# A change to a kernel

A Trainium2 kernel in Tile. Each change is traced through the code before it is run; then its result is given, and at the end why.

## The inputs

From the reference program:

~~~python
D_MODEL = 1024
BATCH = 1
SEQ = 2048
DEPTH = 1
GRID_W = 64
F32 = jnp.float32
EPS = 1e-6
HY_WIDTH = D_MODEL // 4
NA_HEAD_DIM = 64
NA_WIDTH = D_MODEL // 2
NA_HEADS = NA_WIDTH // NA_HEAD_DIM
POOL_WIDTH = D_MODEL // 4
POOL_WINDOWS = (2, 4, 8, 16)
POOL_GROUPS = len(POOL_WINDOWS)
POOL_GROUP_DIM = POOL_WIDTH // POOL_GROUPS
IN_WIDTH = 3 * HY_WIDTH + 3 * NA_WIDTH + POOL_WIDTH
SHORT_CONV = 3
FILTER_EMB = 33
FILTER_BANDS = (FILTER_EMB - 1) // 2
FILTER_HIDDEN = 64
DECAY_FAST = 0.3
DECAY_SLOW = 1.5
DECAY_TARGET = 1e-2
NA_KH_MAX = 8
NA_KW = 16
N_EXPERTS = 16
EC_CAPACITY = 2
EXPERT_FF = 2 * D_MODEL
kernel_name = 'hybrid_hyena_natten_pool_ecmoe_encoder'
_drawn_inputs = setup_inputs
def setup_inputs(seed: int = 0) -> dict:
    key = jax.random.key(seed)
    ks = jax.random.split(key, 24)
    n = lambda k, s, sc: jax.random.normal(k, s, F32) * sc
    gain = lambda k, s: 1.0 + 0.02 * jax.random.normal(k, s, F32)
    L_ = DEPTH
    return {
        'x': jax.random.normal(ks[0], (BATCH, SEQ, D_MODEL), F32),
        'norm1_g': gain(ks[1], (L_, D_MODEL)),
        'w_in': n(ks[2], (L_, D_MODEL, IN_WIDTH), D_MODEL ** -0.5),
        'hy_short_w': n(ks[3], (L_, SHORT_CONV, 3 * HY_WIDTH), SHORT_CONV ** -0.5),
        'hy_short_b': n(ks[4], (L_, 3 * HY_WIDTH), 0.02),
        'hy_f_w1': n(ks[5], (L_, FILTER_EMB, FILTER_HIDDEN), FILTER_EMB ** -0.5),
        'hy_f_b1': n(ks[6], (L_, FILTER_HIDDEN), 0.02),
        'hy_f_w2': n(ks[7], (L_, FILTER_HIDDEN, FILTER_HIDDEN), FILTER_HIDDEN ** -0.5),
        'hy_f_b2': n(ks[8], (L_, FILTER_HIDDEN), 0.02),
        'hy_f_wout': n(ks[9], (L_, FILTER_HIDDEN, 2 * HY_WIDTH), FILTER_HIDDEN ** -0.5),
        'hy_f_freq': gain(ks[10], (L_, FILTER_HIDDEN)),
        'hy_skip': n(ks[11], (L_, HY_WIDTH), 1.0),
        'na_rpb': n(ks[12], (L_, NA_HEADS, 2 * NA_KH_MAX - 1, 2 * NA_KW - 1), 0.02),
        'pool_w': n(ks[13], (L_, POOL_GROUPS, POOL_GROUP_DIM, POOL_GROUP_DIM), POOL_GROUP_DIM ** -0.5),
        'pool_scale': 1.0 + 0.1 * jax.random.normal(ks[14], (L_, POOL_WIDTH), F32),
        'mix_norm_g': gain(ks[15], (L_, D_MODEL)),
        'w_out': n(ks[16], (L_, D_MODEL, D_MODEL), D_MODEL ** -0.5),
        'norm2_g': gain(ks[17], (L_, D_MODEL)),
        'w_router': n(ks[18], (L_, D_MODEL, N_EXPERTS), D_MODEL ** -0.5),
        'w_gate': n(ks[19], (L_, N_EXPERTS, D_MODEL, EXPERT_FF), D_MODEL ** -0.5),
        'w_up': n(ks[20], (L_, N_EXPERTS, D_MODEL, EXPERT_FF), D_MODEL ** -0.5),
        'w_down': n(ks[21], (L_, N_EXPERTS, EXPERT_FF, D_MODEL), EXPERT_FF ** -0.5),
        'final_g': gain(ks[22], (D_MODEL,)),
    }
def setup_inputs(seed=0):
    import zlib
    import numpy as np
    out = dict(_drawn_inputs(seed))
    spreads = {}
    factors = {'hy_short_b': 3.504,
     'hy_f_b1': 3.81,
     'hy_f_b2': 3.735,
     'hy_f_freq': 4.953,
     'na_rpb': 4.748,
     'mix_norm_g': 3.292,
     'norm2_g': 4.972,
     'final_g': 2.827}
    for name, (base, spread) in spreads.items():
        noise = np.random.default_rng([zlib.crc32(name.encode()), seed]).standard_normal(out[name].shape)
        drawn = base * np.exp(spread * noise) if base else spread * noise
        out[name] = __import__('jax').numpy.asarray(drawn.astype(out[name].dtype))
    for name, factor in factors.items():
        out[name] = (out[name] * factor).astype(out[name].dtype)
    return out
~~~

## The kernel

This version passes the check below. Parts that the changes do not touch are left out, as marked.

~~~python
import contextlib
import itertools
import math
import numpy as np
import concourse.bass as bass
import concourse.tile as tile
from concourse import mybir
F = mybir.dt.float32
R = mybir.dt.float32r
BF = mybir.dt.bfloat16
I32 = mybir.dt.int32
U32 = mybir.dt.uint32
AF = mybir.ActivationFunctionType
OP = mybir.AluOpType
AX = mybir.AxisListType
PSUM = bass.MemoryType.PSUM
DRAM = bass.MemoryType.DRAM
L = 2048
D = 1024
EPS = 1e-6
NE = 16
CAP = 256
FF = 2048
BIG = 1.0e30
DIGITS = (4, 4, 4, 3)
MAGIC = 12582912.0
TWO_PI_BELOW = 6.283185
F1, F2, H1, HZ, HY = 0,0,0,0,0
def _parts(m):
    m = np.ascontiguousarray(m).astype(np.float32)
    h = ((m.view(np.uint32) + np.uint32(0x800)) & np.uint32(0xFFFFF000)).view(np.float32)
    return h, m - h
def _consts():
    c = {}
    c["ident"] = np.eye(128, dtype=np.float32)
    n1 = np.arange(128)
    n2 = np.arange(16)
    n = 16 * n1[:, None] + n2[None, :]
    j = np.arange(64)
    fwd = np.zeros((128, 16, 2, 64, 2))
    inv = np.zeros((64, 2, 16, 2, 128))
    for a in range(2):
        k1 = 2 * j + a
        th = 2.0 * np.pi * ((n[:, :, None] * k1[None, None, :]) % 4096) / 4096.0
        fwd[:, :, a, :, 0] = np.cos(th)
        fwd[:, :, a, :, 1] = -np.sin(th)
        tt = np.transpose(th, (2, 1, 0))
        inv[:, 0, :, a, :] = np.cos(tt) * (2.0 / 4096.0)
        inv[:, 1, :, a, :] = -np.sin(tt) * (2.0 / 4096.0)
    alt = 1.0 - 2.0 * (n1 % 2)
    fwd[:, :, 0, 0, 1] = alt[:, None]
    inv[0, 1, :, 0, :] = alt[None, :] * (2.0 / 4096.0)
    c["dft_f"] = np.stack(_parts(fwd.reshape(128, 16, 2, 128)), axis=2)
    c["dft_g"] = np.ascontiguousarray(fwd.reshape(128, 16, 2, 128)).astype(np.float32)
    c["dft_i"] = np.ascontiguousarray(inv.reshape(128, 16, 2, 128)).astype(np.float32)
    k2 = np.arange(16)
    ph = 2.0 * np.pi * ((n2[:, None] * k2[None, :]) % 16) / 16.0
    cs, sn = np.cos(ph), np.sin(ph)
    ph32 = 2.0 * np.pi * ((n2[:, None] * (1 + 2 * k2[None, :])) % 32) / 32.0
    c32, s32 = np.cos(ph32), np.sin(ph32)
    z = np.zeros((4, 2, 16, 2, 4, 16))
    iv = np.zeros((2, 4, 16, 4, 2, 16))
    for s in range(4):
        z[s, 0, :, 0, s, :] = cs
        z[s, 1, :, 0, s, :] = sn
        z[s, 0, :, 1, s, :] = -sn
        z[s, 1, :, 1, s, :] = cs
        iv[0, s, :, s, 0, :] = cs.T
        iv[1, s, :, s, 0, :] = -sn.T
        iv[0, s, :, s, 1, :] = sn.T
        iv[1, s, :, s, 1, :] = cs.T
    z0, iv0 = z.copy(), iv.copy()
    z0[0] = 0.0
# ... lines 74 to 108 left out
    edge = np.zeros((128, 2, 16), f32)
    for g, w in enumerate((2, 4, 8, 16)):
        rows = slice((g % 2) * 64, (g % 2) * 64 + 64)
        wr[rows, g // 2] = 1.0 / w
        for q in range(16):
            tt = q if q < 8 else L - 16 + q
            cnt = min(L, tt + w // 2) - max(0, tt - w // 2)
            edge[rows, g // 2, q] = f32(1.0) / f32(cnt)
    c["pool_e"] = np.concatenate([wr, edge.reshape(128, 32)], axis=1)
    p = np.arange(128)
    c["same_e"] = (p[:, None] % 16 == p[None, :] % 16).astype(f32)
    c["prev_e"] = ((p[:, None] % 16 == p[None, :] % 16) & (p[:, None] // 16 < p[None, :] // 16)).astype(f32)
    jt = np.array([[q * 4.0 ** (n - 1 - k) * 2.0 ** (-9 * ph) for q in range(4)]
                   for ph, n in enumerate(DIGITS) for k in range(n)], f32)
    c["search"] = np.tile(jt.reshape(1, -1), (128, 1))
    c["iota"] = np.tile(np.arange(256, dtype=f32)[None], (128, 1))
# ... lines 125 to 129 left out
def _layouts(a):
    f = np.zeros((128, 451), np.float32)
    f[0:33, 0:64] = a["hy_f_w1"][0]
    for h in range(2):
        r = slice(h * 64, h * 64 + 64)
        f[r, 64 + h * 64:128 + h * 64] = a["hy_f_w2"][0]
        f[r, 192:448] = a["hy_f_wout"][0][:, h * 256:h * 256 + 256]
        for q, n in enumerate(("hy_f_b1", "hy_f_b2", "hy_f_freq")):
            f[r, 448 + q] = a[n][0]
    g = np.zeros((128, 258), np.float32)
# ... lines 140 to 148 left out
    return {"par_f": f, "par_p": g, "par_h": h, "rpb_r": np.ascontiguousarray(rpb).reshape(120, 31)}
def _bc(ap, n, rows=128):
    return bass.AP(tensor=ap.tensor, offset=ap.offset, ap=[[0, rows], [1, n]])
class Trunk:
    def __init__(self, tc, i, o, c):
        self.tc, self.nc, self.i, self.o, self.c = tc, tc.nc, i, o, c
        self.n = 0
    def name(self, s):
        self.n += 1
        return f"{s}_{self.n}"
    def sb(self, pool, shape, tag, dt=F, bufs=None):
        kw = {} if bufs is None else {"bufs": bufs}
        return pool.tile(list(shape), dt, tag=tag, name=self.name(tag), **kw)
    def bank(self, tag, shape=(128, 512)):
        pool, bufs = self.psb[tag]
        return pool.tile(list(shape), F, tag=tag, name=self.name(tag), bufs=bufs)
    def rms(self, pool, ss, n, w):
        a = self.sb(pool, [128, w], f"rms_a{w}", bufs=2)
        self.nc.gpsimd.tensor_scalar(a, ss, 1.0 / n, EPS, op0=OP.mult, op1=OP.add)
        r = self.sb(pool, [128, w], f"rms_r{w}", bufs=2)
        self.nc.gpsimd.tensor_tensor(r, a, self.mhalf[:, 0:w], op=OP.pow)
        self.mark = self.nc.cur_bb.bb.instructions[-1]
        return r
    def split(self, hi, lo, src):
        self.nc.scalar.activation(hi, src, AF.Copy)
        self.nc.vector.tensor_tensor(lo, src, hi.bitcast(F), op=OP.subtract)
    def mm3(self, out, lh, ll, rh, rl, start, stop):
        mm = self.nc.tensor.matmul
        mm(out, lhsT=lh, rhs=rh, start=start, stop=False)
        mm(out, lhsT=lh, rhs=rl, start=False, stop=False)
        mm(out, lhsT=ll, rhs=rh, start=False, stop=stop)
    def prep(self, pool, early, chunk, out):
        nc = self.nc
        x = self.i["x"].rearrange("b s d -> (b s) d")
        th = self.sb(pool, [128, 8, 512], "hT_h", R, bufs=2)
        tl = self.sb(pool, [128, 8, 512], "hT_l", R, bufs=2)
        out[chunk] = th, tl
        for t in range(4):
            xt = self.sb(early, [128, D], "x0", bufs=4)
            nc.sync.dma_start(xt, x[(chunk * 4 + t) * 128:(chunk * 4 + t + 1) * 128])
            if chunk + t == 0:
                nc.sync.dma_start(self.g1, _bc(self.i["norm1_g"], D))
            sq = self.sb(pool, [128, D], "e2", BF, bufs=4)
            ss = self.sb(pool, [128, 1], "ss1", bufs=3)
            nc.scalar.activation(sq, xt, AF.Square, accum_out=ss)
            rs = self.rms(pool, ss, D, 1)
            nc.vector.scalar_tensor_tensor(xt, xt, rs, self.g1, op0=OP.mult, op1=OP.mult)
            for q in range(2):
                pt = self.bank("tp")
                for d in range(4):
                    dd = q * 4 + d
                    nc.tensor.transpose(pt[:, d * 128:(d + 1) * 128], xt[:, dd * 128:(dd + 1) * 128], self.ident)
                pv = pt.rearrange("p (d t) -> p d t", d=4)
                self.split(th[:, q * 4:q * 4 + 4, t * 128:(t + 1) * 128],
                           tl[:, q * 4:q * 4 + 4, t * 128:(t + 1) * 128], pv)
            yield
    def proj(self, pool, early):
        nc, i = self.nc, self.i
        w_in = i["w_in"][0].rearrange("(c p) n -> p c n", p=128)
        self.g1 = self.sb(early, [128, D], "g1", bufs=1)
        ht = {}
        for _ in self.prep(pool, early, 0, ht):
            pass
        groups = ((1, 2), (0, 9), (7, 8), (5, 6), (3, 4))
        for half, group in itertools.product(range(2), groups):
            if 3 in group:
                rows = slice(half * 16, half * 16 + 16)
                for k, (c0, k0, nk) in enumerate(self.CB):
                    nc.gpsimd.dma_start(self.Vc[k][rows], self.Vd.rearrange("(r c) n -> r c n", c=64)[rows, k0:k0 + nk])
            w = {}
            for s in group:
                wh, wl = [], []
                for q in range(2):
                    raw = self.sb(pool, [128, 4, 256], "w1_r", bufs=2)
                    nc.sync.dma_start(raw, w_in[:, q * 4:q * 4 + 4, s * 256:(s + 1) * 256])
                    h = self.sb(pool, [128, 4, 256], "w1_h", R, bufs=4)
                    l = self.sb(pool, [128, 4, 256], "w1_l", R, bufs=4)
                    self.split(h, l, raw)
                    wh += [h[:, d] for d in range(4)]
                    wl += [l[:, d] for d in range(4)]
                w[s] = wh, wl
            for ch in range(2):
                chunk = half * 2 + ch
                ahead = None
                if group == groups[-1] and chunk == 1 or group == groups[0] and ch == 0:
                    ahead = self.prep(pool, early, chunk + 1, ht)
                for s, m in itertools.product(group, range(2)):
                    if ahead:
                        next(ahead)
                    self.slab(pool, s, m, chunk, *w[s], *ht[chunk])
                    yield half, s
    def slab(self, pool, s, m, chunk, wh, wl, hh, hl):
        nc = self.nc
        pt = self.bank("mm")
        if s in (7, 8):
            for t2 in range(2):
                sl = slice((m * 2 + t2) * 128, (m * 2 + t2 + 1) * 128)
                for d in range(8):
                    self.mm3(pt[:, t2 * 256:(t2 + 1) * 256], hh[:, d, sl], hl[:, d, sl],
                             wh[d], wl[d], d == 0, d == 7)
            ev = self.sb(pool, [128, 2, 256], "e2", bufs=4)
            nc.scalar.activation(ev, pt.rearrange("p (a b) -> p a b", a=2), AF.Copy)
            t0 = (chunk * 4 + m * 2) * 128
            dst = self.Vd[t0:t0 + 256, (s - 7) * 256:(s - 6) * 256]
            nc.scalar.dma_start(dst.rearrange("(a p) n -> p a n", p=128), ev)
            return
        for d in range(8):
            self.mm3(pt, wh[d][:, m * 128:(m + 1) * 128], wl[d][:, m * 128:(m + 1) * 128],
                     hh[:, d, :], hl[:, d, :], d == 0, d == 7)
        tok = slice(chunk * 512, chunk * 512 + 512)
        if s in (3, 4):
            qh = self.sb(pool, [128, 4, 8, 16], "e2", R, bufs=4)
            ql = self.sb(pool, [128, 4, 8, 16], "e2", R, bufs=4)
            pv = pt.rearrange("p (r b c) -> p b r c", r=8, b=4)
            nc.scalar.activation(qh[:, 0:2], pv[:, 0:4:3], AF.Copy, scale=-0.125)
            nc.scalar.activation(qh[:, 2:4], pv[:, 1:3], AF.Copy, scale=-0.125)
            for k, b in enumerate(self.QB):
                nc.vector.scalar_tensor_tensor(ql[:, k], pv[:, b], -0.125, qh[:, k].bitcast(F),
                                               op0=OP.mult, op1=OP.subtract)
            r0 = (s - 3) * 256 + m * 128
            for eng, dst, src in ((nc.scalar, self.QHd, qh), (nc.gpsimd, self.QLd, ql)):
                eng.dma_start(dst[r0:r0 + 128, tok].bitcast(F), src.rearrange("p b r c -> p (b r c)").bitcast(F))
        elif s in (5, 6):
            kh = self.sb(pool, [128, 512], "e2", R, bufs=4)
            kl = self.sb(pool, [128, 512], "e2", R, bufs=4)
            self.split(kh, kl, pt)
            r0 = (s - 5) * 256 + m * 128
            nc.scalar.dma_start(self.KHd[r0:r0 + 128, tok].bitcast(F), kh.bitcast(F))
            nc.gpsimd.dma_start(self.KLd[r0:r0 + 128, tok].bitcast(F), kl.bitcast(F))
        else:
            ev = self.sb(pool, [128, 512], "e2", bufs=4)
            nc.scalar.activation(ev, pt, AF.Copy)
            r0 = (s if s < 3 else 3) * 256 + m * 128
            nc.scalar.dma_start(self.Ud[r0:r0 + 128, tok], ev)
    def filt(self, pool):
        nc, i, c = self.nc, self.i, self.c
        sb = lambda shape, tag, dt=F, bufs=1: self.sb(pool, shape, tag, dt, bufs)
        t2 = lambda shape=(128, 512), dt=F: sb(shape, "t2", dt, 8)
        t4 = lambda shape, dt=F: sb(shape, "t4", dt, 5)
        pf = sb([128, 451], "f_par")
        nc.gpsimd.dma_start(pf, c["par_f"])
        if HZ + HY + F2 < 3:
            nc.gpsimd.dma_start(self.d3, c["dft_3"])
        if HZ + HY + F2 > 0:
            nc.gpsimd.dma_start(self.d2.bitcast(F), c["dft_2"])
        w1, w2, wo = pf[0:33, 0:64], pf[:, 64:192], pf[:, 192:448]
# ... lines 295 to 297 left out
        def sine(out, src, b):
            u, k, r = t2(), t2(), t2()
            nc.vector.tensor_scalar(u, src, par[:, b:b + 1], par[:, 3:4], op0=OP.add, op1=OP.mult)
            nc.vector.tensor_scalar(k, u, MAGIC, None, op0=OP.add)
            nc.vector.scalar_tensor_tensor(r, k, MAGIC, u, op0=OP.subtract, op1=OP.subtract, reverse1=True)
            nc.scalar.activation(out, r, AF.Sin, scale=TWO_PI_BELOW)
        hid = sb([128, L], "f_hid")
        for b in range(4):
            fe = t4([33, 2, 512])
            nc.gpsimd.dma_start(fe, c["feat"][:, :, b * 512:(b + 1) * 512])
            p1 = self.bank("fl")
# ... lines 309 to 317 left out
        for q in range(8):
            n0 = 2 * q
            dec = t4([128, 2, 2, 256])
            nc.gpsimd.dma_start(dec, c["decay"][:, n0:n0 + 2])
            if F1:
                fm = sb([128, 2, 2, 2, 128], "f_dft", R, 2)
                nc.gpsimd.dma_start(fm.bitcast(F), c["dft_f"][:, n0:n0 + 2])
# ... lines 325 to 329 left out
                pf = self.bank("fl", (128, 2, 256))
                for e in range(2):
                    nc.tensor.matmul(pf[:, e, :], lhsT=hv[h * 64:h * 64 + 64, n0 + e, :], rhs=wo[h * 64:h * 64 + 64, :],
                                     start=True, stop=True)
                f = t2((128, 2, 256))
                nc.vector.tensor_tensor(f, pf, dec[:, :, h, :], op=OP.mult)
                fb.append(f)
            for a in range(2):
                eo, eh = t2((128, 2, 256), R), t2((128, 2, 256), R) if F1 else None
                nc.gpsimd.tensor_tensor(eo.bitcast(F), fb[0], fb[1], op=OP.subtract if a else OP.add)
                if F1:
                    self.split(eh, eo, eo.bitcast(F))
                pa = self.bank("tp", (128, 2, 256))
                for e in range(2):
                    if F1:
                        self.mm3(pa[:, e, :], fm[:, e, 0, a, :], fm[:, e, 1, a, :], eh[:, e, :], eo[:, e, :], True, True)
                    else:
                        nc.tensor.matmul(pa[:, e, :], lhsT=fm[:, e, a, :], rhs=eo[:, e, :].bitcast(F), start=True, stop=True)
                self.to_groups(t2((128, 2, 256)), self.Fd, a, n0, pa)
            yield
        for g4 in range(8):
            at, ah = t4([128, 4, 256], R), t4([128, 4, 256], R) if F2 else None
            nc.gpsimd.dma_start(at.bitcast(F), self.Fd[g4 * 4:g4 * 4 + 4].rearrange("g p n -> p g n"))
            if F2:
                self.split(ah, at, at.bitcast(F))
            ht = t4([128, 4, 256])
            for g2 in range(2):
                ph = self.bank("fl", (128, 2, 256))
                for e in range(2):
                    k, x = g2 * 2 + e, 0 if g4 + g2 + e else 2
                    if F2:
                        self.mm3(ph[:, e, :], self.d2[:, 0, x], self.d2[:, 1, x], ah[:, k, :], at[:, k, :], True, True)
                    else:
                        nc.tensor.matmul(ph[:, e, :], lhsT=self.d3[:, x], rhs=at[:, k, :].bitcast(F), start=True, stop=True)
                nc.scalar.activation(ht[:, g2 * 2:g2 * 2 + 2, :], ph, AF.Copy)
            nc.scalar.dma_start(self.Hd[g4 * 4:g4 * 4 + 4].rearrange("g p n -> p g n"), ht)
            yield
    def to_groups(self, ev, dst, a, n0, pa):
        self.nc.scalar.activation(ev, pa, AF.Copy)
        v = dst.rearrange("(a g) (r n) c -> a (g r) n c", a=2, n=16)
        self.nc.scalar.dma_start(v[a, :, n0:n0 + 2, :], ev)
    def hyena(self, pool):
        nc, i, c = self.nc, self.i, self.c
        sb = lambda shape, tag, dt=F, bufs=1: self.sb(pool, shape, tag, dt, bufs)
        t2 = lambda dt=F: sb([128, 2, 256], "t2", dt, 8)
        t4 = lambda shape, dt=F: sb(shape, "t4", dt, 5)
        ph = sb([128, 26], "hy_par")
        nc.gpsimd.dma_start(ph, c["par_h"])
        sw = ph[:, 0:18].rearrange("p (t k) -> p t k", k=3)
        sbias, skip = ph[:, 18:24], ph[:, 24:26]
        N = 1024
        def conv(t, y, part):
            u = t4([128, N + 2])
            a = part * N
            lo, hi = max(a - 1, 0), min(a + N + 1, L)
            if part == 0:
                nc.gpsimd.memset(u[:, 0:1], 0.0)
            else:
                nc.gpsimd.memset(u[:, N + 1:N + 2], 0.0)
            nc.gpsimd.dma_start(u[:, lo - a + 1:hi - a + 1], self.Ud[t * 128:(t + 1) * 128, lo:hi])
            nc.scalar.activation(y, u[:, 1:N + 1], AF.Identity, scale=sw[:, t, 1:2], bias=sbias[:, t:t + 1])
            nc.vector.scalar_tensor_tensor(y, u[:, 0:N], sw[:, t, 0:1], y, op0=OP.mult, op1=OP.add)
            nc.vector.scalar_tensor_tensor(y, u[:, 2:N + 2], sw[:, t, 2:3], y, op0=OP.mult, op1=OP.add)
        zs = [sb([128, L], f"hy_z{h}") for h in range(2)]
        for h in range(2):
            z = zs[h]
            for part in range(2):
                zp = z[:, part * N:part * N + N]
                x1 = t4([128, N])
                conv(2 + h, x1, part)
                conv(4 + h, zp, part)
                nc.gpsimd.tensor_tensor(zp, zp, x1, op=OP.mult)
                yield
        for q in range(8):
            n0 = 2 * q
            if H1:
                fm = sb([128, 2, 2, 2, 128], "f_dft", R, 2)
                nc.gpsimd.dma_start(fm.bitcast(F), c["dft_f"][:, n0:n0 + 2])
            else:
                fm = sb([128, 2, 2, 128], "f_dft", F, 2)
                nc.gpsimd.dma_start(fm, c["dft_g"][:, n0:n0 + 2])
            pt = self.bank("tp", (128, 2, 2, 128))
            for e in range(2):
                for h in range(2):
                    nc.tensor.transpose(pt[:, e, h, :], zs[h].rearrange("p (a b) -> p b a", b=16)[:, n0 + e, :], self.ident)
            if H1:
                zh, zl = t2(R), t2(R)
                self.split(zh, zl, pt.rearrange("p e h c -> p e (h c)"))
            else:
                zh = t2()
                nc.scalar.activation(zh, pt.rearrange("p e h c -> p e (h c)"), AF.Copy)
            for a in range(2):
                pa = self.bank("tp", (128, 2, 256))
                for e in range(2):
                    if H1:
                        self.mm3(pa[:, e, :], fm[:, e, 0, a, :], fm[:, e, 1, a, :], zh[:, e, :], zl[:, e, :], True, True)
                    else:
# ... lines 427 to 429 left out
        for g4 in range(8):
            gr = slice(g4 * 4, g4 * 4 + 4)
            at, ah = t4([128, 4, 256], R), t4([128, 4, 256], R) if HZ else None
            nc.gpsimd.dma_start(at.bitcast(F), self.Zd[gr].rearrange("g p n -> p g n"))
            if HZ:
                self.split(ah, at, at.bitcast(F))
            h1 = t4([128, 4, 256])
            h2 = t4([128, 4, 256])
            src = self.Hd[gr].rearrange("g p n -> p g n")
            nc.sync.dma_start(h1[0:64], src[0:64])
# ... lines 440 to 451 left out
            for g2 in range(2):
                gs = slice(g2 * 2, g2 * 2 + 2)
                first = [g4 * 4 + g2 * 2 + e == 0 for e in range(2)]
                pz = self.bank("fl", (128, 2, 256))
                for e in range(2):
                    k, x = g2 * 2 + e, 2 if first[e] else 0
                    if HZ:
                        self.mm3(pz[:, e, :], self.d2[:, 0, x], self.d2[:, 1, x], ah[:, k, :], at[:, k, :], True, True)
                    else:
                        nc.tensor.matmul(pz[:, e, :], lhsT=self.d3[:, x], rhs=at[:, k, :].bitcast(F), start=True, stop=True)
                y, y1, yh = t2(R), t2(), t2(R) if HY else None
                yf = y.bitcast(F)
                nc.vector.tensor_tensor(yf, pz, h1[:, gs], op=OP.mult)
                for q in range(2):
                    i0, o0 = slice(q * 64, q * 64 + 64), slice(64 - q * 64, 128 - q * 64)
                    nc.vector.tensor_tensor(y1[o0], pz[i0], h2[i0, gs], op=OP.mult)
                nc.vector.scalar_tensor_tensor(yf, y1, self.sign, yf, op0=OP.mult, op1=OP.add)
                if HY:
                    self.split(yh, y, yf)
                pb = self.bank("tp", (128, 2, 256))
                for e in range(2):
                    x = 3 if first[e] else 1
                    if HY:
                        self.mm3(pb[:, e, :], self.d2[:, 0, x], self.d2[:, 1, x], yh[:, e, :], y[:, e, :], True, True)
                    else:
# ... lines 477 to 489 left out
        for q in range(8):
            gi = sb([128, 2, 2, 128], "f_dft", F, 2)
            nc.gpsimd.dma_start(gi, c["dft_i"][:, q * 2:q * 2 + 2])
            bt = t4([128, 2, 2, 256])
            nc.gpsimd.dma_start(bt, bv[:, :, q * 2:q * 2 + 2, :])
            py = self.bank("fl", (128, 2, 2, 128))
# ... lines 496 to 509 left out
    def pooling(self, pool):
        nc, i, c = self.nc, self.i, self.c
        sb = lambda shape, tag, dt=F, bufs=1: self.sb(pool, shape, tag, dt, bufs)
        t4 = lambda shape: sb(shape, "po4", F, 3)
        pp_ = sb([128, 258], "po_par")
        nc.gpsimd.dma_start(pp_, c["par_p"])
# ... lines 516 to 521 left out
        N = 512
        W = N + 16
        add = lambda o, a, b: nc.vector.tensor_tensor(o, a, b, op=OP.add)
        for q in range(4):
            for h in range(2):
                u = t4([128, W])
                lo, hi = max(q * N - 8, 0), min(q * N + N + 8, L)
                if q == 0:
# ... lines 530 to 532 left out
                nc.gpsimd.dma_start(u[:, lo - q * N + 8:hi - q * N + 8], self.Ud[768 + h * 128:768 + (h + 1) * 128, lo:hi])
                a = t4([128, W])
                b = t4([128, W])
                add(a[:, 1:W], u[:, 0:W - 1], u[:, 1:W])
                if h == 0:
# ... lines 538 to 557 left out
    QB = (0, 3, 1, 2)
    CB = ((0, 0, 24), (16, 8, 32), (32, 24, 32), (48, 40, 24))
    RB = ((0, 0, 11), (8, 4, 15), (16, 12, 15), (24, 20, 12))
    def bias_tables(self, pool):
        nc = self.nc
        big = self.sb(pool, [128, 704], "t4", bufs=5)
        nc.gpsimd.memset(big, BIG)
        neg = self.sb(pool, [120, 31], "b_n")
# ... lines 566 to 568 left out
        cols = (((0, 9, 8, 0, 0, 1), (9, 7, 7, -1, 8, 0)), ((0, 16, 16, -1, 8, 0),), ((0, 9, 8, -1, 8, 0), (9, 7, 0, 0, 9, 1)))
        for k, cb in enumerate((0, 1, 3)):
            nk = self.CB[cb][2]
            nc.sync.dma_start(self.Cd[k].rearrange("q (x r) c -> (q x) (r c)", x=8), big[:, 0:15 * nk])
            yield
            for h in range(2):
                dst = self.Ce[k].rearrange("v q (x r) -> (v q x) r", x=4)[h * 512:h * 512 + 512]
                nc.sync.dma_start(dst.rearrange("(p x) r -> p x r", x=4),
                                  big[:, None, 0:22 * nk].to_broadcast([128, 4, 22 * nk]))
                yield
        for k, cb in enumerate((0, 1, 3)):
            nk = self.CB[cb][2]
            dst, src = self.Cd[k], self.Nd
            for q0, n, w, ws, d, ds in cols[k]:
                nc.sync.dma_start(
                    bass.AP(tensor=dst.tensor, offset=dst.offset + q0 * 120 * nk + w, ap=[[120 * nk + ws, n], [nk, 120], [1, 16]]),
                    bass.AP(tensor=src.tensor, offset=src.offset + d, ap=[[ds, n], [31, 120], [1, 16]]))
            yield
        for k, cb in enumerate((0, 1, 3)):
            nk = self.CB[cb][2]
            src = self.Cd[k]
            nc.sync.dma_start(self.Ce[k][:, :, 28 * nk:60 * nk],
                              bass.AP(tensor=src.tensor, offset=src.offset, ap=[[4 * nk, 8], [60 * nk, 32], [1, 32 * nk]]))
            yield
    def load_bias(self, tb, hg, rb, cb):
        k = (0, 1, 1, 2)[cb]
        row = 4 * self.CB[cb][2]
        src = self.Ce[k]
        parts = (((0, 4, 0, 1, 4, 0, 0, 11), (4, 4, 4, 0, 4, 1, 0, 15)), ((0, 4, 4, 0, 0, 1, 0, 15),), (),
                 ((5, 3, 5, 1, 7, 0, 3, 12),))[rb]
        for q0, n, v, vs, a, as_, d, nr in parts:
            self.nc.sync.dma_start(
                tb[q0 * 16:(q0 + n) * 16, d * row:(d + nr) * row],
                bass.AP(tensor=src.tensor, offset=src.offset + (v * 32 + hg) * 22 * row + a * row,
                        ap=[[vs * 32 * 22 * row + as_ * row, n], [44 * row, 16], [1, nr * row]]))
    def attention(self, kpool, get_pool):
        nc = self.nc
        kb = lambda shape, tag, dt=F, bufs=1: self.sb(kpool, shape, tag, dt, bufs)
        sb = lambda shape, tag, dt=F, bufs=1: self.sb(pool, shape, tag, dt, bufs)
        units = [(hg, rb, g) for hg in range(2) for rb in range(4) for g in range(2)]
        pool = None
# ... lines 610 to 613 left out
        def chunks_of(rb, wide):
            nkr, nkc = self.RB[rb][2], 32 if wide else 24
            rc = 5 if nkr == 15 and not wide else 4
            chunks = [(x, min(rc, nkr - x)) for x in range(0, nkr, rc)]
            full = sum(n == rc for x, n in chunks)
            parts = [(0, full, rc * nkc)]
            if full < len(chunks):
                parts.append((full, len(chunks), chunks[-1][1] * nkc))
            return chunks, parts
        def load(u):
            hg, rb, g = units[u]
            _, k0, nkr = self.RB[rb]
            src = lambda d, a, b: d[hg * 256:hg * 256 + 256].rearrange("(h p) t -> p h t", p=64)[:, :, a:b].bitcast(F)
            k = None
            if g == 0:
                k = kb([128, 4, 960], "at_k", R, 2)
                have = 0
                if rb:
                    _, p0, pn = self.RB[rb - 1]
                    have = (p0 + pn - k0) * 64
                    nc.gpsimd.tensor_copy(k[:, :, 0:have], keys[0][:, :, (k0 - p0) * 64:pn * 64])
                keys[0] = k
                for half, d in ((0, self.KHd), (1, self.KLd)):
                    nc.sync.dma_start(k[half * 64:half * 64 + 64, :, have:nkr * 64].bitcast(F),
                                      src(d, k0 * 64 + have, (k0 + nkr) * 64))
            q1 = kb([128, 4, 256], "at_q1", R, 2)
            q2 = low[u % 2]
# ... lines 641 to 643 left out
            for cb in (1,) if g else (0, 3):
                if rb == 0:
                    bias[cb] = kb([128, 60 * self.CB[cb][2]], f"at_t{cb}")
                self.load_bias(bias[cb], hg, rb, cb)
            return k, q1, q2
        def load_values(u):
            hg, rb, g = units[u]
            k0 = self.RB[rb][1]
            chunks, parts = chunks_of(rb, g)
            vs = []
            for cb in self.QB[g * 2:g * 2 + 2]:
                nkc = self.CB[cb][2]
                src = self.Vc[cb].rearrange("r c n -> (r c) n")[:, hg * 256:hg * 256 + 256]
                values = lambda t0, n, p: src[t0:t0 + n * p].rearrange("(i p) n -> p i n", p=p)
                if g:
                    if rb == 0:
                        wide[cb] = sb([128, 8, 256], f"at_vw{cb}")
                        nc.sync.dma_start(wide[cb], values(0, 8, 128))
                    v = wide[cb][:, k0 // 4:min(k0 // 4 + 4, 8)]
                else:
                    v = sb([128, 3, 256], "at_v", F, 2)
                    for ca, cz, rows in parts:
                        nc.sync.dma_start(v[0:rows, ca:cz, :], values((k0 + chunks[ca][0]) * nkc, cz - ca, rows))
                vs.append(v)
# ... lines 668 to 750 left out
        sb = lambda shape, tag, dt=F, bufs=1: self.sb(pool, shape, tag, dt, bufs)
# ... lines 752 to 773 left out
        sb = lambda shape, tag, dt=F, bufs=bufs: self.sb(pool, shape, tag, dt, bufs)
# ... lines 775 to 805 left out
        sb = lambda shape, tag, dt=F, bufs=1: self.sb(pool, shape, tag, dt, bufs)
# ... lines 807 to 891 left out
    def top_tokens(self, pool):
        nc = self.nc
        sb = lambda shape, tag, dt=F, bufs=1: self.sb(pool, shape, tag, dt, bufs)
        same, prev = self.masks
        jt = self.jt
        aff = self.pa[:, 0:256].bitcast(I32)
        def digits(ph):
            raw = sb([128, 256], "tk_raw", I32, 1)
            low = 30 - 2 * sum(DIGITS[:ph + 1])
            nc.vector.tensor_scalar(raw, aff, low, (1 << 2 * DIGITS[ph]) - 1, op0=OP.logical_shift_right, op1=OP.bitwise_and)
            yield
            d = sb([128, 256], "tk_d", BF, 2)
            nc.vector.tensor_scalar(d, raw, 2.0 ** (-9 * ph), None, op0=OP.mult)
            part.append(d)
            yield
# ... lines 907 to 909 left out
        r = 0
        for ph, n in enumerate(DIGITS):
            if ph == 0:
                v = part[0]
# ... lines 914 to 954 left out
        part = []
        for k, m in enumerate((gt, eq)):
            run = sb([128, 256], f"tk_run{k}")
            nc.vector.tensor_tensor_scan(run, m, zero, off[:, k:k + 1], op0=OP.add, op1=OP.add)
# ... lines 959 to 966 left out
    def experts(self, pool):
        nc, i = self.nc, self.i
        sb = lambda shape, tag, dt=F, bufs=1: self.sb(pool, shape, tag, dt, bufs)
        wg = i["w_gate"][0].rearrange("e (c p) n -> e p c n", p=128)
        wu = i["w_up"][0].rearrange("e (c p) n -> e p c n", p=128)
# ... lines 972 to 983 left out
        def weights(src):
            raw = sb(list(src.shape), "mo_raw", F, 3)
            nc.sync.dma_start(raw, src)
            h = sb(list(src.shape), "mo_wh", R, 3)
            l = sb(list(src.shape), "mo_wl", R, 3)
            self.split(h, l, raw)
            return h, l
# ... lines 991 to 1014 left out
        def lookahead(e):
# ... lines 1016 to 1019 left out
            for h in range(2):
                for q in range(2):
                    pt = self.bank("tp", (128, 4, 128))
                    for d in range(4):
                        dd = q * 4 + d
                        nc.tensor.transpose(pt[:, d, :], xg[h][:, dd * 128:(dd + 1) * 128], self.ident)
                    sl = (slice(None), slice(q * 4, q * 4 + 4), slice(h * 128, h * 128 + 128))
                    self.split(xh[sl], xl[sl], pt)
                    self.first = nc.cur_bb.bb.instructions[-1]
# ... lines 1029 to 1034 left out
        for e in range(NE):
# ... lines 1036 to 1038 left out
            for f in range(8):
                if e == 0 and f == 1:
                    late.close()
                    late.enter_context(self.tc.issue_after(first))
                if e == 1 and f == 0:
                    late.close()
                acc = []
                for src in (wg, wu):
                    w, wlo = weights(src[e, :, :, f * 256:f * 256 + 256])
                    pt = self.bank("mm", (128, 2, 256))
                    for m in range(2):
                        ms = slice(m * 128, m * 128 + 128)
                        for d in range(8):
                            self.mm3(pt[:, m, :], w[:, d, ms], wlo[:, d, ms], xh[:, d, :], xl[:, d, :], d == 0, d == 7)
# ... lines 1053 to 1056 left out
                self.split(hh[:, f * 2:f * 2 + 2], hl[:, f * 2:f * 2 + 2], s)
                if f == 3 and e + 1 < NE:
                    nxt = lookahead(e + 1)
            po = [[self.bank("mm") for n in range(2)] for h in range(2)]
            for u in range(8):
                w, wlo = weights(wd[e, :, u * 2:u * 2 + 2, :])
                for h in range(2):
                    for n in range(2):
                        for d in range(2):
                            dd = u * 2 + d
                            ts = slice(h * 128, h * 128 + 128)
                            ns = slice(n * 512, n * 512 + 512)
                            self.mm3(po[h][n], hh[:, dd, ts], hl[:, dd, ts], w[:, d, ns], wlo[:, d, ns], dd == 0, dd == 15)
            last = e == NE - 1
            if last:
                self.final_all(pool, gf, out)
            for h in range(2):
                off = bass.IndirectOffsetOnAxis(ap=idx[:, h:h + 1].bitcast(U32), axis=0)
                y = sb([128, D], "mo_y", F, 2)
                if not last:
                    for n in range(2):
                        nc.scalar.activation(y[:, n * 512:n * 512 + 512], po[h][n], AF.Copy, scale=gate[:, h:h + 1])
                    nc.gpsimd.indirect_dma_start(out=self.Acc, out_offset=off, in_=y, in_offset=None, compute_op=OP.add)
                else:
                    xa = sb([128, D], "mo_xa", F, 2)
                    nc.gpsimd.indirect_dma_start(out=xa, out_offset=None, in_=self.Acc, in_offset=off)
                    for n in range(2):
                        ns = slice(n * 512, n * 512 + 512)
                        nc.vector.scalar_tensor_tensor(xa[:, ns], po[h][n], gate[:, h:h + 1], xa[:, ns],
                                                       op0=OP.mult, op1=OP.add)
                    self.final_norm(pool, y, xa, gf)
                    nc.gpsimd.indirect_dma_start(out=out, out_offset=off, in_=y, in_offset=None)
    def final_norm(self, pool, y, x, gf):
        ss = self.sb(pool, [128, 1], "fn_ss", bufs=2)
        self.nc.scalar.activation(y, x, AF.Square, accum_out=ss)
        rs = self.rms(pool, ss, D, 1)
        self.nc.vector.scalar_tensor_tensor(y, x, rs, gf, op0=OP.mult, op1=OP.mult)
    def final_all(self, pool, gf, out):
        for t in range(16):
            rows = slice(t * 128, t * 128 + 128)
            x = self.sb(pool, [128, D], "mo_xa", bufs=2)
            self.nc.sync.dma_start(x, self.Acc[rows])
            y = self.sb(pool, [128, D], "mo_y", bufs=2)
            self.final_norm(pool, y, x, gf)
            self.nc.sync.dma_start(out[rows], y)
    def run(self, stages=("all",), dbg=None):
        tc, nc = self.tc, self.nc
        from contextlib import ExitStack
        with ExitStack() as st:
            pool = lambda name, **k: st.enter_context(tc.tile_pool(name=name, bufs=1, **k))
            dr = pool("dram", space=DRAM)
            cp = pool("consts")
            dt = lambda n, s, d=F: dr.tile(list(s), d, name=n)
            self.Ud = dt("Ud", [1024, L])
            self.Vd = dt("Vd", [L, 512])
            self.Vc = [dt(f"Vc{k}", [32, cb[2], 512]) for k, cb in enumerate(self.CB)]
            self.QHd, self.QLd, self.KHd, self.KLd = [dt(n, [512, L], R) for n in ("QHd", "QLd", "KHd", "KLd")]
            self.Fd, self.Hd, self.Zd, self.Bd = [dt(n, [32, 128, 256]) for n in ("Fd", "Hd", "Zd", "Bd")]
# ... lines 1115 to 1117 left out
            self.mixers = ((self.Yhd, 0, 2), (self.Yad, 2, 4), (self.Ypd, 6, 2))
            self.Cd = [dt(f"Cd{k}", [16, 120, n]) for k, n in enumerate((24, 32, 24))]
            self.Nd = dt("Nd", [120, 31])
            self.Acc = dt("Acc", [L, D])
            self.Hr = dt("Hr", [L, D + NE])
            self.ident = cp.tile([128, 128], F, name="ident")
            nc.sync.dma_start(self.ident, self.c["ident"])
            self.ones = cp.tile([128, 1], F, name="ones")
            nc.vector.memset(self.ones, 1.0)
            self.mhalf = cp.tile([128, 16], F, name="mhalf")
            nc.vector.memset(self.mhalf, -0.5)
            self.sign = cp.tile([128, 1], F, name="sign")
            nc.gpsimd.memset(self.sign[0:64], -1.0)
            nc.gpsimd.memset(self.sign[64:128], 1.0)
            self.Ce = [dt(f"Ce{k}", [8, 32, 88 * n]) for k, n in enumerate((24, 32, 24))]
            def psum(name, **bufs):
                p = tc.alloc_tile_pool(name=name, bufs=1, space=PSUM, reuse_waits="tile")
                self.psb.update({k: (p, v) for k, v in bufs.items()})
                return p
            def sbuf(name, side):
                return tc.alloc_tile_pool(name=name, bufs=1, side=side, reuse_waits="tile")
            def steps(gen, n=None):
                for _ in gen:
                    if n is not None:
                        n -= 1
                        if n == 0:
                            return True
                return False
            self.psb = {}
            left, right = "left", "right"
            psf = psum("psum_f", fl=2)
            psa = psum("psum_a", mm=3, tp=3)
            proj = sbuf("proj", left)
            fpool = sbuf("filt", right)
            if HZ + HY + F2 < 3:
                self.d3 = self.sb(proj, [128, 4, 128], "d3")
            if HZ + HY + F2 > 0:
                self.d2 = self.sb(proj, [128, 2, 4, 128], "d2", R)
            side, bias = self.filt(fpool), self.bias_tables(fpool)
            mark = kpool = hy = None
            n = 0
            for half, s in self.proj(proj, fpool):
                n += 1
                if not half:
                    mark = mark or self.mark
                    with tc.issue_after(mark):
                        steps(side, 1)
                        if n > 10 and n % 2 == 0:
                            steps(bias, 1)
                    continue
                if hy is None and s == 0:
                    steps(side)
                    steps(bias)
                    fpool.release()
                    hpool = sbuf("hyena", right)
                    hy, side = self.hyena(hpool), self.pooling(hpool)
                    n = 0
                if hy is not None and kpool is None:
                    n += 1
                    if n > 8:
                        steps(side, 1)
                    if not steps(hy, 3):
                        steps(side)
                        hpool.release()
                        kpool = sbuf("attnk", right)
            psa.release()
            psf.release()
            psa = psum("psum_b", s=3, tp=3, o=2)
            pools = {}
            def left_pools():
                proj.release()
                pools["wo"] = sbuf("wo", left)
                pools["early"] = sbuf("early", left)
                pools["attn"] = sbuf("attn", left)
                return pools["attn"]
            at = self.attention(kpool, left_pools)
            n = 0
            for _ in at:
                n += 1
                if n == 2:
                    wo = self.load_wo(pools["wo"])
                elif n > 9:
                    with tc.issue_after(self.mark_act), tc.issue_after(self.mark_dve):
                        if n % 6 == 0:
                            steps(wo, 1)
                        if n == 108:
                            ready = self.mix(pools["early"], 0)
            steps(wo)
            psa.release()
            kpool.release()
            pools["attn"].release()
            psa = psum("psum_c", mm=4, tp=2, s=1, o=1)
            tpool = sbuf("topk", right)
            self.jt = self.sb(tpool, [128, sum(DIGITS), 4], "search")
            nc.scalar.dma_start(self.jt, self.c["search"].rearrange("p (r q) -> p r q", q=4))
            self.slot = self.sb(tpool, [128, 256], "slot")
            self.masks = []
            for n in ("same_e", "prev_e"):
                raw = self.sb(tpool, [128, 128], "tk_raw", bufs=1)
                nc.scalar.dma_start(raw, self.c[n])
                m = self.sb(tpool, [128, 128], n, BF)
                nc.vector.tensor_copy(m, raw)
                self.masks.append(m)
            opool = sbuf("outp", right)
            self.out_proj(opool, ready)
            opool.release()
            pools["early"].release()
            pools["wo"].release()
            self.top_tokens(tpool)
            psa.release()
            psa = psum("psum_d", mm=6, tp=2)
# ... lines 1229 to 1233 left out
_INS = ["x", "norm1_g", "w_in", "hy_short_w", "hy_short_b", "hy_f_w1", "hy_f_b1", "hy_f_w2", "hy_f_b2",
        "hy_f_wout", "hy_f_freq", "hy_skip", "na_rpb", "pool_w", "pool_scale", "mix_norm_g", "w_out",
        "norm2_g", "w_router", "w_gate", "w_up", "w_down", "final_g"]
def kernel(**inputs):
# ... lines 1238 to 1242 left out
    for n in _INS:
        a = np.ascontiguousarray(inputs[n])
        arrays[f"in_{n}"] = a
        i[n] = nc.dram_tensor(f"in_{n}", a.shape, mybir.dt.from_np(a.dtype), kind="ExternalInput").ap()
    arrays.update({f"c_{n}": a for n, a in (_consts() | _layouts(inputs)).items()})
    for n in [n[2:] for n in arrays if n.startswith("c_")]:
        a = arrays[f"c_{n}"]
        c[n] = nc.dram_tensor(f"c_{n}", a.shape, mybir.dt.from_np(a.dtype), kind="ExternalInput").ap()
    o = nc.dram_tensor("out_0", (1, L, D), F, kind="ExternalOutput").ap()
# ... lines 1252 to 1256 left out
~~~

## The check

Each version is built for the chip and then run in the instruction-level simulator with its race detector on. The run must end, and the outputs must be finite and agree with the reference within bounds. A version can fail by a data race, a semaphore race, a deadlock, NaN or inf, wrong values, a read of memory that it has not written, or a refusal by the build. The simulator fills memory that was never written with NaN and refuses most reads of bytes that still belong to an earlier tile. Tile gives a tile its slot at its first write; tiles of one tag take their slots in the order in which the code first writes them, while other ready work may be reordered; a deadlock over slots is found when the kernel is built. The race detector takes semaphore waits and drains, with what follows from them, as order. Queue order serves between TensorE's matmuls and transposes, except in the row-tile case below; on another engine it does not order a compute instruction's write after an earlier compute instruction's read, whatever the distance. It also counts as data races, when nothing orders them, two engines on one PSUM bank and 32-partition quadrant, reads included; two matmuls from different row tiles of one tiling mode into one bank and quadrant; and two Pool instructions in which different Q7 cores both read or both write the same 16 partitions, the cores being counted from each operand's start partition. A wait on an engine's compute instruction covers its earlier compute instructions. Most reads of SBUF or PSUM bytes last written under another tensor's name are refused, padding included.

## Change 1, to the kernel above

~~~diff
--- before.py
+++ after.py
@@ -25,7 +25,7 @@
 DIGITS = (4, 4, 4, 3)
 MAGIC = 12582912.0
 TWO_PI_BELOW = 6.283185
-F1, F2, H1, HZ, HY = 0,0,0,0,0
+F1, F2, H1, HZ, HY = 0, 0, 0, 0, 0
 def _parts(m):
     m = np.ascontiguousarray(m).astype(np.float32)
     h = ((m.view(np.uint32) + np.uint32(0x800)) & np.uint32(0xFFFFF000)).view(np.float32)
@@ -211,10 +211,8 @@
             pass
         groups = ((1, 2), (0, 9), (7, 8), (5, 6), (3, 4))
         for half, group in itertools.product(range(2), groups):
-            if 3 in group:
-                rows = slice(half * 16, half * 16 + 16)
-                for k, (c0, k0, nk) in enumerate(self.CB):
-                    nc.gpsimd.dma_start(self.Vc[k][rows], self.Vd.rearrange("(r c) n -> r c n", c=64)[rows, k0:k0 + nk])
+            if 3 in group and not half:
+                self.copy_values(half)
             w = {}
             for s in group:
                 wh, wl = [], []
@@ -237,6 +235,10 @@
                         next(ahead)
                     self.slab(pool, s, m, chunk, *w[s], *ht[chunk])
                     yield half, s
+    def copy_values(self, half):
+        rows = slice(half * 16, half * 16 + 16)
+        for k, (c0, k0, nk) in enumerate(self.CB):
+            self.nc.gpsimd.dma_start(self.Vc[k][rows], self.Vd.rearrange("(r c) n -> r c n", c=64)[rows, k0:k0 + nk])
     def slab(self, pool, s, m, chunk, wh, wl, hh, hl):
         nc = self.nc
         pt = self.bank("mm")
@@ -372,7 +374,7 @@
         nc, i, c = self.nc, self.i, self.c
         sb = lambda shape, tag, dt=F, bufs=1: self.sb(pool, shape, tag, dt, bufs)
         t2 = lambda dt=F: sb([128, 2, 256], "t2", dt, 8)
-        t4 = lambda shape, dt=F: sb(shape, "t4", dt, 5)
+        t4 = lambda shape, dt=F: sb(shape, "t4", dt, 6)
         ph = sb([128, 26], "hy_par")
         nc.gpsimd.dma_start(ph, c["par_h"])
         sw = ph[:, 0:18].rearrange("p (t k) -> p t k", k=3)
@@ -1180,6 +1182,7 @@
                         steps(side)
                         hpool.release()
                         kpool = sbuf("attnk", right)
+            self.copy_values(1)
             psa.release()
             psf.release()
             psa = psum("psum_b", s=3, tp=3, o=2)
~~~

### Trace

1. The diff in order.
 - Flags line: only spaces are added. F1, F2, H1, HZ and HY stay 0.
 - `proj`: the inline loop copying `Vd` to `Vc[k]` becomes `if 3 in group and not half: self.copy_values(half)`. It touches DRAM tiles `Vd` and `Vc0..3` on the gpsimd DMA queue.
 - New method `copy_values(half)`: same four DMAs, same rows and `k0:k0 + nk`.
 - `hyena`: tag `t4` goes from 5 to 6 slots in the SBUF pool "hyena" on the right side.
 - `run`: `self.copy_values(1)` is added after the projection loop, before `psa.release()`.

2. The flags. Tuple assignment is unaffected by spacing, so all branches remain those of the flag-zero kernel. Closed.

3. Which copies are issued, and when. `groups` ends with (3, 4), and `3 in group` holds once per half. With half = 0, `not half` is True, so `copy_values(0)` runs with rows 0:16 at its old position. With half = 1 the call is skipped, and after the loop `copy_values(1)` runs with rows 16:32. Every (k, rows) pair is still written exactly once: 4 + 4 = 8 DMAs. The name `half` inside the method is its own argument, so the leftover loop variable in `run` plays no part.

4. Shapes and names. For k = 0, CB is (0, 0, 24): destination `Vc[0][16:32]` is [16, 24, 512]. The source is `Vd` viewed as [32, 64, 512], sliced to [16:32, 0:24], also [16, 24, 512]. For k = 2, (32, 24, 32) gives columns 24:56 and [16, 32, 512]. For k = 3, (48, 40, 24) gives columns 40:64, exactly the edge. `self.CB` is a class attribute, `self.Vc` and `self.Vd` are set in `run` before anything else, and `self.nc` is set in the constructor. DRAM to DRAM through gpsimd, F to F without a cast, is the form used before. All legal.

5. Could the moved copy read `Vd` rows not yet written? Half 1 needs tokens 1024 to 2047. `slab` writes them for s in (7, 8): t0 = (chunk*4 + m*2)*128. For chunk 2, m 0, t0 = 1024; for chunk 3, m 1, t0 = 1792 with rows up to 2048. Column blocks are (s-7)*256, thus 0:256 and 256:512. Group (7, 8) of half 1 is traced before (5, 6) and (3, 4), hence before the end of the loop. The writers are `nc.scalar.dma_start(dst..., ev)` into the same DRAM tile `Vd`, so a read-after-write dependency and its wait are generated from the tile history. Moving the reader later only lengthens the distance.

6. Could anything overwrite `Vd` before the later read? In the printed code only `slab` writes `Vd`, and all such writes precede it. No writer follows. The pool `dram` lives to the end of the `ExitStack`, so none of the releases around the call frees those bytes.

7. Could a reader of `Vc` be traced before the write? This is the serious question for a moved write. The reads are in `load_values`: for g = 1, rb = 0, `values(0, 8, 128)` takes 1024 rows of [32*32], including grid rows 16 to 31; for g = 0 the early reads take rows from k0. `load_values` is local to `attention`. The generator is created by `at = self.attention(kpool, left_pools)` after `copy_values(1)`, and its body starts only at `for _ in at`. Within the projection loop the side work is `filt`, `bias_tables`, `hyena` and `pooling`; their printed lines name Fd, Hd, Zd, Ud, Cd, Ce and Nd, not Vc. Their left-out lines cannot be checked, though the attention reads are those that matter. At rb = 0 the sync DMA must wait for both gpsimd copies, and the tracked dependency supplies that. The Trainium skill's DMA page states that two DMAs on one queue are not ordered and that a completion semaphore is needed; the generated semaphore provides it here even across queues.

8. Neighbours on gpsimd. Before the new calls come the last `QLd` stores of slab s = 4; after them comes attention's `nc.gpsimd.tensor_copy(k..., keys[0]...)` for rb > 0. The copies touch no SBUF data tile, so there is no shared operand and no pair of Pool compute instructions made adjacent on the same partitions. Can they block? Their only producers are scalar DMAs fed by ScalarE evacuations of earlier matmuls, none waiting on attention. No cycle forms.

9. The removed block took no waits that others borrowed: at half 1 it stood before the weight loads of group (3, 4), whose tiles `w1_r`, `w1_h` and `w1_l` have their own tracked dependencies. Any wait previously covered by that gpsimd position is recomputed, since waits are assigned after tracing. `self.mark` is taken inside `rms`, right after a pow instruction, and cannot pick up a copy. The new call is outside both `issue_after` blocks, as the old call was.

10. Slots of `t4` in `hyena`. The largest tile is `u` of [128, 1026] fp32 = 4104 bytes, padded to 4128. Five slots are 20640 bytes and six are 24768: growth 4128. At q or g4 trips the tiles are at, h1, h2 and so on, sharing the 6 slots. A seventh tile needed while six are held now waits for a slot, where before the sixth did. Does the sixth slot break a hold? `zs` tiles have their own tags and conv holds only x1 and u, so one more slot merely relaxes the waits. A deadlock cannot be introduced by it in the printed lines.

11. Is there room? Left side `proj`: hT_h and hT_l 65536, w1_r 8192, w1_h and w1_l 32768, e2 8192, small tiles 224, d3 2048, giving 116960. Consts are about 640. Right side hyena: t2 16384, t4 24768, z 16384, f_dft 4096, hy_par 128, po_par 1056, po4 6336, giving 69152. The total is 186752 against about 212992 usable, so about 26 KB remain for tiles in left-out lines. The `filt` pool at the same spot already has about 71584 visible bytes (g1 4096, x0 16384, t2 16384, t4 20480, f_hid 8192, f_dft if 2048 each, f_par 1824, b_n 128), more than the visible new hyena sum. The unseen lines of hyena and pooling prevent an exact total, but no overflow is shown.

12. Does the shift of addresses in hpool matter for `kpool`? It is allocated after `hpool.release()` with `reuse_waits="tile"`, so reuse waits follow the tiles actually overlapped, including the sixth slot. That slot gets written before each read by DMA or conv; the boundary columns `u[:, 0:1]` and `u[:, N + 1:N + 2]` are memset as needed, while lo and hi fill the rest: part 0 fills columns 1 to 1025, part 1 fills 0 to 1024. No column of the new slot stays unwritten.

13. Weighing. No fault was found. The riskiest access is the first `Vc` read of rows 16 to 31 by attention, closed by `self.copy_values(1)` being traced before `at = self.attention(kpool, left_pools)`. What remains is unseen SBUF use in the hyena pool against a margin near 26 KB. The forecast is that the version passes.

Verdict before the run: it passes the check (chance of passing: 95 in 100).

### Result

The version passed the check.

## Why change 1 passed

A near version produced NaN or inf:

~~~text
NonfiniteError: Vd_61 has 49152 nan elements, 25%
~~~

From that version to this one:

~~~diff
--- before.py
+++ after.py
@@ -1181,7 +1181,7 @@
                     if not steps(hy, 3):
                         steps(side)
-                        self.copy_values(1)
                         hpool.release()
                         kpool = sbuf("attnk", right)
+            self.copy_values(1)
             psa.release()
             psf.release()
~~~

The dangerous place is the moved read of `Vd` rows 16:32. A tracked dependency on a writer exists only if the writer is traced first: this follows from how tile history is built, and the code supplies the order. In half 1, group (7, 8) traces its `nc.scalar.dma_start(dst..., ev)` stores, then (5, 6) and (3, 4) follow. `self.copy_values(1)` stands after the whole loop, so all those stores precede it, and `at = self.attention(kpool, left_pools)` comes later, so `Vc` is whole before `load_values`.

The near version called `self.copy_values(1)` inside the loop, as soon as `steps(hy, 3)` ran out. Its message counts 49152 NaN in `Vd_61`, 25%. The first copy reads 16 x 24 x 512 = 196608 elements, a quarter of which is 49152. That is half the rows (chunk 3) times half the columns (one 256-wide block). Likely the missing block is s = 8 of chunk 3. With hyena started at the first s = 0 slab of half 1, this fits its end on the 14th slab: eight of group (0, 9), then six of (7, 8). Hyena's yield count is partly left out, so the trip is inferred from the message. No wait from the tile history can cover stores not yet traced; the position after the loop removes that dependence on hyena's length.

On a chip. No chip run of this version is shown, and a pass in the simulator leaves that open.

The trace in hindsight. The forecast was right. Step 5 decided it: tokens 1024 to 2047 and both 256-wide column blocks are stored before the loop ends. Step 7 closed the other side, the `Vc` reads traced after the copy. Recounted: t0 = 1024 and 1792, 69152 bytes in the visible hyena sum, 186752 in total, about 26 KB left of about 208 KiB. Steps 7, 10 and 11 left open unseen lines of filt, bias_tables, hyena and pooling; the pass settles for the simulator and build that six `t4` slots fit and that no earlier `Vc` read breaks.

To carry over. When a DRAM copy is moved among interleaved Python generators, check that every store it reads is traced before the call on the trip where it runs, since a tracked dependency can only reach back to writers already traced.
